# Transformer block: windowed attention, retention and product-key expert retrieval

A Trainium2 kernel in raw Bass, and a series of changes to it. Each change is traced through the code, then its result is given.

The kernel handles 1024 tokens in four groups of two 128-token tiles. For each group `EARLY` computes norms, attention, retention and the output projection and starts the expert lookup, while `LATE` finishes query, keys, top, pick and index for the remaining heads. Retrieval runs in 68 quarters: `pool` gathers `u` and `v` rows into a ring of 12 slots, `dve` forms dot products and part of the weighted sum, and `pe` sums the other `v` rows through diagonal matrices that `act` builds. Inside the group loop `pe`, `act` and `dve` each run a quarter of `retrieve` and then that quarter's share of this group's `LATE` or the next group's `EARLY`, and `hand_over` moves results from the next-group buffers into the current ones. Counting semaphores order the engines against each other; most of their thresholds are computed from the order of `STAGES`, `CHUNKS` and `GATHERS`.

## The inputs

The reference program's inputs, by name, type and shape:

~~~text
x: float32 [1, 1024, 1024]
norm_mix: float32 [1, 1024]
w_in: float32 [1, 1024, 5888]
att_sinks: float32 [1, 8]
w_att_branch: float32 [1, 512, 1024]
w_ret_branch: float32 [1, 1024, 1024]
w_out: float32 [1, 1024, 1024]
norm_ffn: float32 [1, 1024]
peer_w_query: float32 [1, 1024, 2048]
peer_sub_keys_1: float32 [1, 128, 128]
peer_sub_keys_2: float32 [1, 128, 128]
peer_u: float32 [1, 16384, 1024]
peer_v: float32 [1, 16384, 1024]
norm_final: float32 [1024]
~~~

## The kernel

This version passes the check below. Parts that the changes do not touch are left out, as marked.

~~~python
from contextlib import ExitStack
import numpy as np
import concourse.bass as bass
from concourse import mybir
ALU = mybir.AluOpType
ACT = mybir.ActivationFunctionType
AX = mybir.AxisListType
F32 = mybir.dt.float32
U32 = mybir.dt.uint32
P = 128
SEQ, D = 1024, 1024
KD = D // P
GT = 2
GROUPS = SEQ // (P * GT)
HEADS, HD, KVH = 8, 64, 2
RH, RQ, RV = 8, 64, 128
PH, NKEY, TOPK = 8, 128, 16
SLOTS = PH * TOPK
EPS = 1e-6
CW = 512
NEG = -1.0e30
LOWEST = -3.0e38
CHUNKS = [("A0", "in", 0, 512), ("A1", "in", 512, 256), ("QR", "in", 768, 512), ("KR", "in", 1280, 512),
          ("V0", "in", 1792, 512), ("V1", "in", 2304, 512), ("G0", "in", 2816, 512), ("G1", "in", 3328, 512),
          ("WA", "att", 0, 1024), ("GA0", "in", 3840, 512), ("GA1", "in", 4352, 512),
          ("GR0", "in", 4864, 512), ("WR0", "ret", 0, 512), ("GR1", "in", 5376, 512), ("WR1", "ret", 512, 512),
          ("WO0", "out", 0, 512), ("WO1", "out", 512, 512),
          ("WQ0", "query", 0, 512), ("WQ1", "query", 512, 512), ("WQ2", "query", 1024, 512), ("WQ3", "query", 1536, 512)]
CHUNK = {c[0]: n for n, c in enumerate(CHUNKS)}
WBUFS = 2
EARLY_HEADS = 2
EARLY = (
    [("norm", 0, 0), ("norm", 1, 0), ("A0", 0, 0), ("A0", 1, 0), ("A1", 0, 0), ("A1", 1, 0),
     ("QR", 0, 0), ("heads", 0, 0), ("QR", 1, 0), ("score", 0, 0), ("KR", 0, 0), ("turn", 0, 0), ("KR", 1, 0),
     ("mix", 0, 0), ("V", 0, 0), ("V", 1, 0), ("heads", 1, 0), ("V", 0, 1), ("score", 1, 0),
     ("V", 1, 1), ("turn", 1, 0), ("G", 0, 0), ("mix", 1, 0), ("G", 1, 0), ("G", 0, 1),
     ("rheads", 0, 0), ("G", 1, 1), ("rscore", 0, 0), ("WA", 0, 0), ("rmix", 0, 0), ("WA", 0, 1), ("retT", 0, 0),
     ("rheads", 1, 0), ("WA", 1, 0), ("rscore", 1, 0), ("WA", 1, 1), ("rmix", 1, 0), ("GA", 0, 0), ("retT", 1, 0),
     ("GA", 1, 0), ("GA", 0, 1), ("GA", 1, 1)]
    + [(k, t, n) for n in range(2) for k in ("GR", "WR") for t in range(GT)]
    + [("mT", 0, 0), ("mT", 1, 0)]
    + [("WO", t, n) for n in range(2) for t in range(GT)]
    + [("norm2", 0, 0), ("norm2", 1, 0)]
    + [(k, None, h) for h in range(EARLY_HEADS) for k in ("query", "keys", "top", "pick", "index")]
)
LATE = [(k, None, h) for h in range(EARLY_HEADS, PH) for k in ("query", "keys", "top", "pick", "index")]
STAGES = EARLY + LATE
BANKS_OF = dict(norm=2, A0=1, A1=1, QR=1, KR=1, V=1, G=1, heads=2, score=4, turn=4, mix=1, rheads=2,
                rscore=2, rmix=4, retT=2, WA=1, GA=1, GR=1, WR=1, mT=2, WO=1, norm2=2, query=1, keys=1)
FILLS = [(s, i) for s in STAGES for i in range(BANKS_OF.get(s[0], 0))]
FILL = {f: n for n, f in enumerate(FILLS)}
NFILL = len(FILLS)
WORKBANKS = 6
ACT_OF = dict(norm=("rms", "xn"), V=("v",), G=("silu",), heads=("qT", "kT"), score=("probs",), turn=("pT",),
              mix=("attT",), rheads=("kT",), rmix=("rms",), retT=("retT",), WA=("m",), GA=("sig",), GR=("sig",),
              mT=("mT",), norm2=("rms", "hT"), query=("qT",), keys=("scores",), pick=("exp",))
DVE_OF = dict(norm=("rstd", "hT"), A0=("q",), A1=("kv",), QR=("q",), KR=("k",), score=("masked",), turn=("normal",),
              rheads=("kw", "qwT"), rscore=("causal",), rmix=("gated", "state"), GA=("m",), WR=("m",),
              WO=("h",), norm2=("rstd", "hn"), top=("top",), pick=("picks",), index=("index",))
def places(made_in):
    order = [(s, r) for s in STAGES for r in made_in.get(s[0], ())]
    return {k: n for n, k in enumerate(order)}, len(order)
ACT_AT, NACT = places(ACT_OF)
DVE_AT, NDVE = places(DVE_OF)
RING = 12
QN = 4
NH2 = GT * PH
QUARTERS = [(h, q) for h in range(NH2 + 1) for q in range(TOPK // QN)]
PE_SHARE = [12] * 6 + [5] * 8 + [8, 8]
def on_pe(h, k):
    n = PE_SHARE[h]
    return k * n // TOPK != (k + 1) * n // TOPK
def gathers():
    out = []
    for h, q in QUARTERS:
        for k in range(QN * q, QN * q + QN):
            if h < NH2:
                out.append(("u", h, k))
            if h:
                out.append(("v", h - 1, k))
    return out
GATHERS = gathers()
GATHER = {g: n for n, g in enumerate(GATHERS)}
NGATHER = len(GATHERS)
def landed_in(g, n):
    return g * (16 * len(range(n % RING, NGATHER, RING))) + 16 * (n // RING + 1)
def last_tenant(n):
    if n >= RING:
        return n - RING, False
    return max(range(n, NGATHER, RING)), True
def used_counts():
    dve = pe = 0
    out = []
    for kind, h, k in GATHERS:
        if kind == "v" and on_pe(h, k):
            pe += 1
        else:
            dve += 1
        out.append((dve, pe))
    return out, dve, pe
USED, NUSED_DVE, NUSED_PE = used_counts()
V_ROWS = [[(h, k) for h in range(t * PH, (t + 1) * PH) for k in range(TOPK)] for t in range(GT)]
PE_ROWS = [[r for r in V_ROWS[t] if on_pe(*r)] for t in range(GT)]
DVE_ROWS = [[r for r in V_ROWS[t] if not on_pe(*r)] for t in range(GT)]
LATE_FROM, LATE_TO, HAND_0, HAND_1 = 2, 24, 65, 6
def share(stages, first, end):
    at = [len(stages) * (n - first) // (end - first) for n in range(first, end + 1)]
    return {n: stages[at[n - first]:at[n - first + 1]] for n in range(first, end)}
LATE_SHARE = share(LATE, LATE_FROM, LATE_TO)
EARLY_SHARE = share(EARLY, LATE_TO, HAND_0)
C_MASK, C_CAUSAL, C_WQ, C_WK, C_SD, C_ID, C_IOTA = 0, 256, 384, 896, 904, 908, 1036
C_ALL = 1052
ROT_R, ROT_A = 64, 16
T_ALL = 2 * (ROT_R + ROT_A)
def shape_constants():
    f = np.float32
    i = np.arange(P)
    c = np.zeros((P, C_ALL), f)
    diff = (i[:, None] + P) - np.arange(2 * P)[None, :]
    band = (diff >= 0) & (diff < P)
    c[:, C_MASK:C_MASK + 256] = np.where(band, 0.0, NEG)
    mask0 = np.where(band & (np.arange(2 * P)[None, :] >= P), 0.0, NEG).astype(f)
    lg = np.log1p(-np.exp2(-5.0 - np.arange(RH)))
    scale = RQ ** -0.5
    c[:, C_CAUSAL:C_CAUSAL + P] = i[None, :] >= i[:, None]
    for half in range(2):
        for pair in range(4):
            h = 2 * pair + half
# ... lines 129 to 144 left out
    return c, rot, mask0
def is_first(g):
    return isinstance(g, int) and g == 0
def build_block(nc, x, norm_mix, w_in, att_sinks, w_att, w_ret, w_out, norm_ffn, w_query, keys1, keys2,
                peer_u, peer_v, norm_final, const_table, rot_table, mask_table, out):
    with ExitStack() as ctx:
        def sb(name, shape, dt=F32):
            return ctx.enter_context(nc.sbuf_tensor(name, shape, dt))
        def sem(name):
            return ctx.enter_context(nc.semaphore(name))
        work = [ctx.enter_context(nc.psum_tensor(f"work{i}", [P, CW], F32)) for i in range(WORKBANKS)]
        vsum = [ctx.enter_context(nc.psum_tensor(f"vsum{i}", [P, CW], F32)) for i in range(2)]
# ... lines 157 to 206 left out
        hqT = ret_parts[:, 3].rearrange("p (a b) -> p a b", a=4)
        mask_first = hn_cur[:, 0, 0:2 * P]
        key_raw = vacc[:, 0:2 * P].rearrange("p (s k) -> p s k", s=2)
        v_r, g_r = vg[:, 0], vg[:, 1]
        retT = retT_hn[:, :].rearrange("p (k t) -> p k t", k=KD)
        hn = retT_hn[:, :].rearrange("p (t d) -> p t d", t=GT)
        scores = vg[:, :, :, :].rearrange("p a b d -> p (a b d)").rearrange("p (t s k) -> p t s k", t=GT, s=2 * PH)
        cands = vg[:, :, :, :].rearrange("p a b d -> p (a b d)").rearrange("p (t h c) -> p t h c", t=GT, h=PH)
        def col(n, w=1):
            return small[:, n:n + w]
        SS, RMS, RSTD = 0, 2, 4
        MX, NM, RSUM, ESNK, DEN = 8, 16, 24, 32, 40
        SSR, RMSR, RINV, GSUM, GINV = 48, 56, 64, 72, 80
        FSS, FRMS, FRSTD = 96, 98, 100
        consts_landed = sem("consts_landed")
        gains_landed = sem("gains_landed")
        late_consts_landed = sem("late_consts_landed")
        set_up = sem("set_up")
        keys_turned = sem("keys_turned")
        keys_kept = sem("keys_kept")
        x_landed = [sem(f"x_landed{t}") for t in range(GT)]
        w_landed = [sem(f"w_landed{b}") for b in range(WBUFS)]
        filled = sem("filled")
        drained = [sem(f"drained{b}") for b in range(WORKBANKS)]
        act_made = sem("act_made")
        dve_made = sem("dve_made")
        act_step = [sem("act_early_step"), sem("act_late_step")]
        dve_step = [sem("dve_early_step"), sem("dve_late_step")]
        row_landed = [sem(f"row_landed{b}") for b in range(RING)]
        used_dve = sem("used_dve")
        used_pe = sem("used_pe")
        gelu_made = sem("gelu_made")
        coef_made = sem("coef_made")
        diag_made = sem("diag_made")
        acc_made = sem("acc_made")
        fin_rms = sem("fin_rms")
        out_made = sem("out_made")
# ... lines 244 to 247 left out
        def act_count(g, stage, result):
            return g * NACT + ACT_AT[(stage, result)] + 1
        def dve_count(g, stage, result):
            return g * NDVE + DVE_AT[(stage, result)] + 1
        def fill_count(g, stage, i=0):
            return g * NFILL + FILL[(stage, i)] + 1
        def bank_of(stage, i=0):
            b = FILL[(stage, i)] % WORKBANKS
            return work[b], drained[b]
        def drain_count(g, stage, i=0):
            n = FILL[(stage, i)]
            return g * len(range(n % WORKBANKS, NFILL, WORKBANKS)) + n // WORKBANKS + 1
        def chunk(name):
            b = CHUNK[name] % WBUFS
            return wbuf[:, b], w_landed[b]
        def chunk_count(g, name):
            n = CHUNK[name]
            return g * (16 * len(range(n % WBUFS, len(CHUNKS), WBUFS))) + 16 * (n // WBUFS + 1)
        W_DRAM = {"in": w_in, "att": w_att, "ret": w_ret, "out": w_out, "query": w_query}
        PER_TILE = 4
        NACC = GT * PER_TILE
        ACC_READ = [t * PER_TILE + 2 for t in range(GT)]
        LAST_USE = {}
        for s in STAGES:
            kind, t, n = s
            name = {"A0": "A0", "A1": "A1", "QR": "QR", "KR": "KR", "WA": "WA"}.get(kind)
            if kind in ("V", "G", "GA", "GR", "WR", "WO"):
                name = f"{kind}{n}"
            if kind == "query":
                name = f"WQ{n // 2}"
            if name:
                LAST_USE[name] = s
        block = ctx.enter_context(nc.Block())
        @block.sync
        def _(sp):
            def loads(g):
                for t in range(GT):
                    if not is_first(g):
                        sp.wait_ge(handed_act, (g - 1) * GT + t + 1)
                    r0 = g * (GT * P) + t * P
                    sp.dma_start(xh[:, t], x[bass.ds(r0, P), :]).then_inc(x_landed[t], 16)
                    sp.dma_start(rot[:, t], rot_table[bass.ds(r0, P), :]).then_inc(x_landed[t], 16)
                    if is_first(g) and t == 0:
                        sp.dma_start(const[:], const_table).then_inc(consts_landed, 16)
                for n, (name, which, c0, cw) in enumerate(CHUNKS):
                    buffer, landed = chunk(name)
                    if n >= WBUFS:
                        last = LAST_USE[CHUNKS[n - WBUFS][0]]
                        sp.wait_ge(filled, fill_count(g, last, BANKS_OF[last[0]] - 1))
                    elif not is_first(g):
                        last = LAST_USE[CHUNKS[max(range(n, len(CHUNKS), WBUFS))][0]]
                        sp.wait_ge(filled, fill_count(g - 1, last, BANKS_OF[last[0]] - 1))
                    src = W_DRAM[which].rearrange("(k p) n -> p k n", p=P)[:, :, c0:c0 + cw]
                    dst = buffer.rearrange("p k n -> p (k n)")[:, 0:src.shape[1] * cw].rearrange(
                        "p (k n) -> p k n", n=cw)
                    sp.dma_start(dst, src).then_inc(landed, 16)
            loads(0)
            with sp.Fori(0, GROUPS - 1) as r:
                loads(r + 1)
        @block.gpsimd
        def _(pool):
            pool.dma_start(gain_mix[:], norm_mix.rearrange("a (k p) -> p (a k)", p=P),
                           allow_slow_non_contiguous=True).then_inc(gains_landed, 16)
            pool.memset(eps_t[:], EPS).then_inc(set_up, 1)
            pool.memset(va[:, 0], 0.0).then_inc(set_up, 1)
            pool.memset(kTa[:, 0:P], 0.0).then_inc(set_up, 1)
            pool.memset(state[:], 0.0).then_inc(set_up, 1)
            pool.dma_start(mask_first, mask_table).then_inc(late_consts_landed, 16)
            pool.dma_start(sinks[:], att_sinks[0].partition_broadcast(P)).then_inc(late_consts_landed, 16)
            for half, keys in enumerate((keys1, keys2)):
                pool.dma_start(key_raw[:, half], keys).then_inc(late_consts_landed, 16)
            pool.dma_start(gain_ffn[:], norm_ffn[0].partition_broadcast(P)).then_inc(late_consts_landed, 16)
            pool.dma_start(gain_fin[:], norm_final.partition_broadcast(P)).then_inc(late_consts_landed, 16)
            def retrieve(g):
                for n, (kind, h, k) in enumerate(GATHERS):
                    t, head = h // PH, h % PH
                    if kind == "u" and k == 0:
                        if head < EARLY_HEADS:
                            pool.wait_ge(handed_dve, g * GT + t + 1)
                            pool.sem_inc(passed, 1)
                        else:
                            pool.wait_ge(dve_made, g * NDVE + DVE_AT[(("index", None, head), "index")] + 1)
                            pool.sem_inc(passed, 1)
                    m, of_last = last_tenant(n)
                    before = g if of_last else g + 1
                    dve, pe = USED[m]
                    kind_m, h_m, k_m = GATHERS[m]
                    if kind_m == "v" and on_pe(h_m, k_m):
                        pool.wait_ge(used_pe, before * NUSED_PE + pe)
                        pool.sem_inc(passed, 1)
                    else:
                        pool.wait_ge(used_dve, before * NUSED_DVE + dve)
                        pool.sem_inc(passed, 1)
                    slot = (h % PH) * TOPK + k
                    pool.indirect_dma_start(
                        rows[:, n % RING], None, (peer_u if kind == "u" else peer_v),
                        bass.IndirectOffsetOnAxis(ap=index_cur[:, h // PH, slot:slot + 1], axis=0),
                    ).then_inc(row_landed[n % RING], 16)
            with pool.Fori(0, GROUPS) as r:
                retrieve(r)
        @block.tensor
        def _(pe):
            def turn(dst, src):
                return pe.transpose(dst, src, ident)
            def project(g, stage, weights, lhs, steps, c0=0, cw=CW):
                bank, free = bank_of(stage)
                pe.wait_ge(free, drain_count(g, stage))
                for k in range(steps):
                    last = pe.matmul(bank[:, 0:cw], lhs[:, k], weights[:, k, c0:c0 + cw],
                                     start=(k == 0), stop=(k == steps - 1))
                last.then_inc(filled, 1)
            def front(g, stage):
# ... lines 360 to 383 left out
                elif kind == "heads":
                    pe.wait_ge(dve_made, dve_count(g, ("A0", t, 0), "q"))
                    bank, free = bank_of(stage, 0)
                    pe.wait_ge(free, drain_count(g, stage, 0))
# ... lines 388 to 392 left out
                    pe.wait_ge(free, drain_count(g, stage, 1))
                    turn(bank[:, 0:P], ka[:, t]).then_inc(filled, 1)
                elif kind == "score":
                    pe.wait_ge(act_made, act_count(g, ("heads", t, 0), "kT"))
# ... lines 397 to 416 left out
                elif kind == "mix":
                    pe.wait_ge(act_made, act_count(g, ("turn", t, 0), "pT"))
                    bank, free = bank_of(stage)
                    pe.wait_ge(free, drain_count(g, stage))
# ... lines 421 to 517 left out
                elif kind == "keys":
                    pe.wait_ge(act_made, act_count(g, ("query", None, n), "qT"))
                    if is_first(g) and n == 0:
                        pe.wait_ge(keys_kept, 1)
                    bank, free = bank_of(stage)
                    pe.wait_ge(free, drain_count(g, stage))
# ... lines 524 to 529 left out
            def retrieve(g, h, q):
                if not h:
                    return
                h -= 1
                t = h // PH
                for k in range(QN * q, QN * q + QN):
                    if not on_pe(h, k):
                        continue
                    n = GATHER[("v", h, k)]
                    pes = USED[n][1]
                    pe.wait_ge(diag_made, g * NUSED_PE + pes)
                    pe.wait_ge(row_landed[n % RING], landed_in(g, n))
                    first, final = (h, k) == PE_ROWS[t][0], (h, k) == PE_ROWS[t][-1]
                    if first:
                        pe.wait_ge(acc_made, (g + 1) * NACC + ACC_READ[0] if t else g * NACC + ACC_READ[GT - 1])
                    for j in range(2):
                        last = pe.matmul(vsum[j][:, :], diag[:, (pes - 1) % 4], rows[:, n % RING, j * CW:(j + 1) * CW],
                                         start=first, stop=final)
                    last.then_inc(used_pe, 1)
            for free in drained:
                pe.sem_inc(free, 1)
            pe.sem_inc(used_pe, NUSED_PE)
            pe.wait_ge(consts_landed, 16)
            for stage in EARLY:
                if stage == ("A0", 0, 0):
                    pe.wait_ge(late_consts_landed, 16 * 6)
                    for half in range(2):
                        last = turn(vsum[0][:, half * P:(half + 1) * P], key_raw[:, half])
                    last.then_inc(keys_turned, 1)
                front(0, stage)
            with pe.Fori(0, GROUPS - 1) as r:
                for n, (h, q) in enumerate(QUARTERS):
                    retrieve(r, h, q)
                    for stage in LATE_SHARE.get(n, ()):
                        front(r, stage)
                    for stage in EARLY_SHARE.get(n, ()):
                        front(r + 1, stage)
            for n, (h, q) in enumerate(QUARTERS):
                retrieve(GROUPS - 1, h, q)
                for stage in LATE_SHARE.get(n, ()):
                    front(GROUPS - 1, stage)
        @block.scalar
        def _(act):
            steps = [0]
            per_group = [None, 16]
            part_now = [0]
            def start_steps(which):
                steps[0], part_now[0] = 0, which
            def end_late():
                act.sem_inc(act_step[1], per_group[1] - steps[0])
            def step_sem():
                return act_step[part_now[0]]
            def next_step(g):
                steps[0] += 1
                return (0 if is_first(g) else g * per_group[part_now[0]]) + steps[0]
            def drain_to(g, stage, i, dst, func=ACT.Copy, view=None):
                act.wait_ge(filled, fill_count(g, stage, i))
                bank, free = bank_of(stage, i)
                src = bank[:, :] if view is None else view(bank)
                act.activation(dst, src, func).then_inc(step_sem(), 1)
                act.wait_ge(step_sem(), next_step(g))
                act.sem_inc(free, 1)
            def front(g, stage):
                kind, t, n = stage
                toks = slice(t * P, t * P + P) if t is not None else None
                if kind == "norm":
# ... lines 596 to 604 left out
                    act.wait_ge(dve_made, dve_count(g, stage, "rstd"))
                    act.activation(hn[:, t], xh[:, t], ACT.Copy, scale=col(RSTD + t)).then_inc(act_made, 1)
                elif kind == "V":
                    if not is_first(g):
# ... lines 609 to 631 left out
                elif kind == "mix":
                    drain_to(g, stage, 0, attT[:, :, toks], view=lambda b: b[:, :].rearrange("p (k q) -> p k q", k=4))
                    if t == GT - 1:
                        act.activation(kTa[:, 0:P], kTa[:, GT * P:(GT + 1) * P], ACT.Copy).then_inc(step_sem(), 1)
                        act.wait_ge(step_sem(), next_step(g))
                        act.activation(va[:, 0], va[:, GT], ACT.Copy).then_inc(step_sem(), 1)
                        act.wait_ge(step_sem(), next_step(g))
                    act.sem_inc(act_made, 1)
# ... lines 640 to 679 left out
                elif kind == "query":
                    if n:
                        act.wait_ge(filled, fill_count(g, ("keys", None, n - 1)))
                    drain_to(g, stage, 0, pqT[:, :, :].rearrange("p a b -> p (a b)"))
                    act.sem_inc(act_made, 1)
# ... lines 685 to 691 left out
            def retrieve(g, h, q):
                if h and q == 0:
                    hp = h - 1
                    n = GATHER[("u", hp, TOPK - 1)]
                    act.wait_ge(used_dve, (g + 1) * NUSED_DVE + USED[n][0])
                    act.activation(dots[:, hp % 2], dots[:, hp % 2], ACT.Gelu).then_inc(gelu_made, 1)
                if h:
                    hp = h - 1
                    t = hp // PH
                    for k in range(QN * q, QN * q + QN):
                        if not on_pe(hp, k):
                            continue
                        n = GATHER[("v", hp, k)]
                        pes = USED[n][1]
                        act.wait_ge(coef_made, g * NH2 + hp + 1)
                        act.wait_ge(used_pe, (g + 1) * NUSED_PE + pes - 4)
                        act.activation(diag[:, (pes - 1) % 4], ident, ACT.Copy,
                                       scale=coef[:, hp % 2, k:k + 1]).then_inc(diag_made, 1)
                    if hp % PH == PH - 1 and q == TOPK // QN - 1:
                        act.wait_ge(acc_made, (g + 1) * NACC + t * PER_TILE + 3)
                        act.activation(vacc[:], h_cur[:, t], ACT.Square, accum_out=col(FSS)).then_inc(fin_rms, 1)
                        act.wait_ge(fin_rms, g * (2 * GT) + 2 * t + 1)
                        act.activation(col(FRMS), col(FSS), ACT.Sqrt, bias=eps_t[:, 0:1],
                                       scale=1.0 / D).then_inc(fin_rms, 1)
                        act.wait_ge(out_made, g * GT + t + 1)
                        act.dma_start(out[bass.ds(g * (GT * P) + t * P, P), :], h_cur[:, t]).then_inc(out_stored[t], 16)
            def hand_over(g, t):
                if not is_first(g):
                    act.wait_ge(out_stored[t], g * 16)
                act.wait_ge(dve_made, dve_count(g, ("WO", t, 1), "h"))
                act.activation(h_cur[:, t], xh[:, t], ACT.Copy).then_inc(handed_act, 1)
            start_steps(0)
            for stage in EARLY:
                if stage == ("V", 0, 0):
                    act.wait_ge(keys_turned, 1)
                    act.activation(keyT[:, :, :].rearrange("p a b -> p (a b)"), vsum[0][:, 0:2 * P],
                                   ACT.Copy).then_inc(keys_kept, 1)
                front(0, stage)
            per_group[0] = steps[0]
            hand_over(0, 0)
            with act.Fori(0, GROUPS - 1) as r:
                start_steps(1)
                for n, (h, q) in enumerate(QUARTERS):
                    if n == HAND_0:
                        assert steps[0] == per_group[0]
                        hand_over(r + 1, 0)
                    retrieve(r, h, q)
                    if n == HAND_1:
                        hand_over(r, 1)
                    for stage in LATE_SHARE.get(n, ()):
                        front(r, stage)
                    if n == LATE_TO - 1:
                        end_late()
                        start_steps(0)
# ... lines 746 to 757 left out
        def _(dve):
# ... lines 759 to 761 left out
            def start_steps(which):
                steps[0], part_now[0] = 0, which
            def end_late():
                dve.sem_inc(dve_step[1], per_group[1] - steps[0])
            def step_sem():
                return dve_step[part_now[0]]
            def next_step(g):
                steps[0] += 1
                return (0 if is_first(g) else g * per_group[part_now[0]]) + steps[0]
            def sixteen_largest(g, jobs):
                for step in range(5):
# ... lines 773 to 785 left out
                    if step < 4:
                        dve.sem_inc(passed, 1)
            def rotate(g, bank, free, dst, src, cos, sin, tmp, rest=None):
                w = src.shape[-1] // 2
                lo, hi = (slice(None),) * (len(src.shape) - 1) + (slice(0, w),), \
# ... lines 791 to 800 left out
            def front(g, stage):
                kind, t, n = stage
                toks = slice(t * P, t * P + P) if t is not None else None
                if kind == "norm":
                    dve.wait_ge(act_made, act_count(g, stage, "rms"))
                    dve.reciprocal(col(RSTD + t), col(RMS + t)).then_inc(dve_made, 1)
                    if t == 0:
                        if not is_first(g):
                            dve.wait_ge(filled, (g - 1) * NFILL + FILL[(("query", None, PH - 1), 0)] + 1)
                    for i in range(2):
                        dve.wait_ge(filled, fill_count(g, stage, i))
# ... lines 812 to 861 left out
                elif kind in ("QR", "KR"):
# ... lines 863 to 867 left out
                    tmp = spare[:, :].rearrange("p (h d) -> p h d", h=RH)
                    if kind == "QR" and t == 0:
                        if not is_first(g):
                            dve.wait_ge(filled, (g - 1) * NFILL + FILL[(("mT", GT - 1, 0), 1)] + 1)
                    cs = rot[:, t, 0:64].unsqueeze(1).to_broadcast([P, RH, ROT_R])
                    sn = rot[:, t, 64:128].unsqueeze(1).to_broadcast([P, RH, ROT_R])
                    dve.tensor_tensor(tmp[:, :, 0:32], s[:, :, 32:64], sn[:, :, 0:32], ALU.mult)
                    dve.tensor_tensor(tmp[:, :, 32:64], s[:, :, 0:32], sn[:, :, 32:64], ALU.mult)
                    dve.tensor_tensor(o, s, cs, ALU.mult).then_inc(step_sem(), 1)
                    dve.wait_ge(step_sem(), next_step(g))
                    dve.tensor_tensor(o, o, tmp, ALU.add).then_inc(step_sem(), 1)
                    dve.wait_ge(step_sem(), next_step(g))
                    dve.sem_inc(free, 1)
                    dve.sem_inc(dve_made, 1)
                elif kind == "score":
                    mask = mask_first if is_first(g) and t == 0 else const[:, C_MASK:C_MASK + 256]
                    if is_first(g) and t == 0:
                        dve.wait_ge(late_consts_landed, 16 * 6)
                    for i in range(4):
                        dve.wait_ge(filled, fill_count(g, stage, i))
                        bank, free = bank_of(stage, i)
                        dve.scalar_tensor_tensor(
                            out=probs[:, 2 * i:2 * i + 2], in0=bank[:, :].rearrange("p (h k) -> p h k", h=2),
                            scalar=HD ** -0.5, in1=mask.unsqueeze(1).to_broadcast([P, 2, 2 * P]),
                            op0=ALU.mult, op1=ALU.add).then_inc(step_sem(), 1)
                        dve.wait_ge(step_sem(), next_step(g))
                        dve.sem_inc(free, 1)
                    dve.tensor_reduce(col(MX, HEADS), probs[:], AX.X, ALU.max).then_inc(step_sem(), 1)
                    dve.wait_ge(step_sem(), next_step(g))
                    dve.tensor_tensor(col(MX, HEADS), col(MX, HEADS), sinks[:], ALU.max).then_inc(step_sem(), 1)
                    dve.wait_ge(step_sem(), next_step(g))
                    dve.tensor_tensor(col(ESNK, HEADS), sinks[:], col(MX, HEADS), ALU.subtract)
                    dve.tensor_scalar(col(NM, HEADS), col(MX, HEADS), -1.0, None, ALU.mult).then_inc(step_sem(), 1)
                    dve.wait_ge(step_sem(), next_step(g))
                    dve.sem_inc(dve_made, 1)
                elif kind == "turn":
                    dve.wait_ge(act_made, act_count(g, ("score", t, 0), "probs"))
                    dve.tensor_tensor(col(DEN, HEADS), col(RSUM, HEADS), col(ESNK, HEADS), ALU.add).then_inc(step_sem(), 1)
# ... lines 906 to 927 left out
                elif kind == "rscore":
                    for c in range(2):
                        dve.wait_ge(filled, fill_count(g, stage, c))
                        bank, free = bank_of(stage, c)
                        dve.tensor_tensor(causal[:, 4 * c:4 * c + 4],
                                                 bank[:, :].rearrange("p (a b) -> p a b", a=4),
                                                 const[:, C_CAUSAL:C_CAUSAL + P].unsqueeze(1).to_broadcast([P, 4, P]), ALU.mult).then_inc(step_sem(), 1)
                        dve.wait_ge(step_sem(), next_step(g))
                        dve.sem_inc(free, 1)
# ... lines 937 to 1002 left out
                elif kind == "top":
                    dve.wait_ge(act_made, g * NACT + ACT_AT[(("keys", None, n), "scores")] + 1)
                    dve.sem_inc(passed, 1)
                    sixteen_largest(g, [(scores[:, tt, 2 * n + half], top_v[:, tt, half], top_i[:, tt, half])
# ... lines 1007 to 1021 left out
                elif kind == "index":
# ... lines 1023 to 1036 left out
                    dve.tensor_tensor(
                        hot_s, part[:, :, :, :].rearrange("p w t s -> p (w t s)").unsqueeze(2).to_broadcast(
                            [P, 2 * both, TOPK]),
                        const[:, C_IOTA:C_IOTA + 16].unsqueeze(1).to_broadcast([P, 2 * both, TOPK]), ALU.is_equal).then_inc(step_sem(), 1)
                    dve.wait_ge(step_sem(), next_step(g))
                    dve.tensor_tensor(
# ... lines 1043 to 1047 left out
                    dve.scalar_tensor_tensor(out=index[:, :, slots], in0=sel[:, 0], scalar=float(NKEY), in1=sel[:, 1],
                                             op0=ALU.mult, op1=ALU.add)
                    dve.wait_ge(act_made, act_count(g, ("pick", None, n), "exp"))
                    dve.tensor_reduce(col(GSUM, GT), expg[:], AX.X, ALU.add).then_inc(step_sem(), 1)
                    dve.wait_ge(step_sem(), next_step(g))
# ... lines 1053 to 1058 left out
            def retrieve(g, h, q):
                for k in range(QN * q, QN * q + QN):
                    if h < NH2:
                        n = GATHER[("u", h, k)]
                        t = h // PH
                        dve.wait_ge(row_landed[n % RING], landed_in(g, n))
                        dve.tensor_tensor_reduce(out=rows[:, n % RING], in0=rows[:, n % RING], in1=hn_cur[:, t],
                                                 scale=1.0, scalar=0.0, op0=ALU.mult, op1=ALU.add,
                                                 accum_out=dots[:, h % 2, k:k + 1]).then_inc(used_dve, 1)
                    if not h:
                        continue
                    hp = h - 1
                    t, s0 = hp // PH, (hp % PH) * TOPK
                    if k == 0:
                        dve.wait_ge(gelu_made, g * NH2 + hp + 1)
                        dve.tensor_tensor(coef[:, hp % 2], dots[:, hp % 2],
                                          gate_cur[:, t, s0:s0 + TOPK], ALU.mult).then_inc(coef_made, 1)
                    if on_pe(hp, k):
                        continue
                    n = GATHER[("v", hp, k)]
                    number = DVE_ROWS[t].index((hp, k))
                    dve.wait_ge(row_landed[n % RING], landed_in(g, n))
                    c = coef[:, hp % 2, k:k + 1]
                    if number == 0:
                        dve.wait_ge(coef_made, g * NH2 + hp + 1)
                        ins = dve.tensor_scalar(vacc[:], rows[:, n % RING], c, None, ALU.mult)
                    else:
                        prev = GATHER[("v", *DVE_ROWS[t][number - 1])]
                        dve.wait_ge(used_dve, (g + 1) * NUSED_DVE + USED[prev][0])
                        if DVE_ROWS[t][number - 1][0] != hp:
                            dve.wait_ge(coef_made, g * NH2 + hp + 1)
                        ins = dve.scalar_tensor_tensor(out=vacc[:], in0=rows[:, n % RING], scalar=c, in1=vacc[:],
                                                       op0=ALU.mult, op1=ALU.add)
                    ins.then_inc(used_dve, 1)
                if h and (h - 1) % PH == PH - 1 and q == TOPK // QN - 1:
                    t = (h - 1) // PH
                    base = (g + 1) * NACC + t * PER_TILE
                    dve.wait_ge(used_dve, (g + 1) * NUSED_DVE + USED[GATHER[("v", *DVE_ROWS[t][-1])]][0])
                    pes = USED[GATHER[("v", *PE_ROWS[t][-1])]][1]
                    dve.wait_ge(used_pe, (g + 1) * NUSED_PE + pes)
                    dve.tensor_tensor(vacc[:, 0:CW], vacc[:, 0:CW], vsum[0][:, :], ALU.add).then_inc(acc_made, 1)
                    dve.tensor_tensor(vacc[:, CW:D], vacc[:, CW:D], vsum[1][:, :], ALU.add).then_inc(acc_made, 1)
                    dve.wait_ge(acc_made, base + 2)
                    dve.wait_ge(handed_act, g * GT + GT)
                    dve.tensor_tensor(h_cur[:, t], h_cur[:, t], vacc[:], ALU.add).then_inc(acc_made, 1)
                    dve.wait_ge(fin_rms, g * (2 * GT) + 2 * t + 2)
                    dve.reciprocal(col(FRSTD), col(FRMS)).then_inc(acc_made, 1)
                    dve.wait_ge(acc_made, base + 4)
                    dve.scalar_tensor_tensor(out=h_cur[:, t], in0=h_cur[:, t], scalar=col(FRSTD), in1=gain_fin[:],
                                             op0=ALU.mult, op1=ALU.mult).then_inc(out_made, 1)
            def hand_over(g, t):
                early = slice(0, EARLY_HEADS * TOPK)
                last_dve, last_pe = GATHER[("v", *DVE_ROWS[t][-1])], GATHER[("v", *PE_ROWS[t][-1])]
                if not is_first(g):
                    dve.wait_ge(used_pe, g * NUSED_PE + USED[last_pe][1])
                if not is_first(g):
                    dve.wait_ge(used_dve, g * NUSED_DVE + USED[last_dve][0])
                dve.wait_ge(dve_made, g * NDVE + DVE_AT[(("index", None, EARLY_HEADS - 1), "index")] + 1)
                dve.tensor_copy(index_cur[:, t, early], index_next[:, t])
                dve.tensor_copy(gate_cur[:, t, early], gate_next[:, t])
                dve.tensor_copy(hn_cur[:, t], hn[:, t]).then_inc(handed_dve, 1)
                dve.wait_ge(handed_dve, g * GT + t + 1)
            dve.sem_inc(used_dve, NUSED_DVE)
            dve.sem_inc(acc_made, NACC)
            dve.wait_ge(consts_landed, 16)
            dve.wait_ge(gains_landed, 16)
            dve.wait_ge(set_up, 4)
            start_steps(0)
            for stage in EARLY:
                front(0, stage)
            per_group[0] = steps[0]
            hand_over(0, 0)
            with dve.Fori(0, GROUPS - 1) as r:
                start_steps(1)
                for n, (h, q) in enumerate(QUARTERS):
                    if n == HAND_0:
                        assert steps[0] == per_group[0]
                        hand_over(r + 1, 0)
                    retrieve(r, h, q)
                    if n == HAND_1:
                        hand_over(r, 1)
                    for stage in LATE_SHARE.get(n, ()):
                        front(r, stage)
                    if n == LATE_TO - 1:
# ... lines 1143 to 1153 left out
_INS = ["x", "norm_mix", "w_in", "att_sinks", "w_att_branch", "w_ret_branch", "w_out", "norm_ffn", "peer_w_query",
        "peer_sub_keys_1", "peer_sub_keys_2", "peer_u", "peer_v", "norm_final"]
def kernel(**inputs):
# ... lines 1157 to 1162 left out
    for name in _INS:
# ... lines 1164 to 1167 left out
        aps[name] = nc.dram_tensor(f"in_{name}", a.shape, _mybir.dt.from_np(a.dtype), kind="ExternalInput").ap()
    const_table, rot_table, mask_table = shape_constants()
    for name, a in (("const_table", const_table), ("rot_table", rot_table), ("mask_table", mask_table)):
        arrays[f"in_{name}"] = a
        aps[name] = nc.dram_tensor(f"in_{name}", a.shape, _mybir.dt.from_np(a.dtype), kind="ExternalInput").ap()
    out = nc.dram_tensor("out_0", (SEQ, D), _mybir.dt.float32, kind="ExternalOutput").ap()
# ... lines 1174 to 1177 left out
~~~

## The check

Each version is built for the chip and then run in the instruction-level simulator with its race detector on. The run must end, and the outputs must be finite and agree with the reference within bounds. A version can fail by a data race (a PSUM bank conflict among them), a semaphore race, a deadlock, NaN or inf, wrong values, a read of memory that it has not written, or a refusal by the build. The simulator fills memory that was never written with NaN and refuses most reads of bytes that still belong to an earlier tile.

## Change 1, to the kernel above

~~~diff
--- before.py
+++ after.py
@@ -66,7 +66,7 @@
 QN = 4
 NH2 = GT * PH
 QUARTERS = [(h, q) for h in range(NH2 + 1) for q in range(TOPK // QN)]
-PE_SHARE = [12] * 6 + [5] * 8 + [8, 8]
+PE_SHARE = [11, 12, 12, 12, 10] + [7] * 11
 def on_pe(h, k):
     n = PE_SHARE[h]
     return k * n // TOPK != (k + 1) * n // TOPK
@@ -102,7 +102,7 @@
 V_ROWS = [[(h, k) for h in range(t * PH, (t + 1) * PH) for k in range(TOPK)] for t in range(GT)]
 PE_ROWS = [[r for r in V_ROWS[t] if on_pe(*r)] for t in range(GT)]
 DVE_ROWS = [[r for r in V_ROWS[t] if not on_pe(*r)] for t in range(GT)]
-LATE_FROM, LATE_TO, HAND_0, HAND_1 = 2, 24, 65, 6
+LATE_FROM, LATE_TO, HAND_0, HAND_1 = 2, 20, 63, 6
 def share(stages, first, end):
     at = [len(stages) * (n - first) // (end - first) for n in range(first, end + 1)]
     return {n: stages[at[n - first]:at[n - first + 1]] for n in range(first, end)}
@@ -219,8 +219,6 @@
         SSR, RMSR, RINV, GSUM, GINV = 48, 56, 64, 72, 80
         FSS, FRMS, FRSTD = 96, 98, 100
         consts_landed = sem("consts_landed")
-        gains_landed = sem("gains_landed")
-        late_consts_landed = sem("late_consts_landed")
         set_up = sem("set_up")
         keys_turned = sem("keys_turned")
         keys_kept = sem("keys_kept")
@@ -280,6 +278,14 @@
         block = ctx.enter_context(nc.Block())
         @block.sync
         def _(sp):
+            sp.dma_start(const[:], const_table).then_inc(consts_landed, 16)
+            sp.dma_start(mask_first, mask_table).then_inc(consts_landed, 16)
+            sp.dma_start(gain_mix[:], norm_mix.rearrange("a (k p) -> p (a k)", p=P), allow_slow_non_contiguous=True).then_inc(consts_landed, 16)
+            for t in range(2):
+                sp.dma_start(key_raw[:, t], (keys1, keys2)[t]).then_inc(consts_landed, 16)
+            sp.dma_start(sinks[:], att_sinks[0].partition_broadcast(P)).then_inc(consts_landed, 16)
+            sp.dma_start(gain_ffn[:], norm_ffn[0].partition_broadcast(P)).then_inc(consts_landed, 16)
+            sp.dma_start(gain_fin[:], norm_final.partition_broadcast(P)).then_inc(consts_landed, 16)
             def loads(g):
                 for t in range(GT):
                     if not is_first(g):
@@ -287,8 +293,6 @@
                     r0 = g * (GT * P) + t * P
                     sp.dma_start(xh[:, t], x[bass.ds(r0, P), :]).then_inc(x_landed[t], 16)
                     sp.dma_start(rot[:, t], rot_table[bass.ds(r0, P), :]).then_inc(x_landed[t], 16)
-                    if is_first(g) and t == 0:
-                        sp.dma_start(const[:], const_table).then_inc(consts_landed, 16)
                 for n, (name, which, c0, cw) in enumerate(CHUNKS):
                     buffer, landed = chunk(name)
                     if n >= WBUFS:
@@ -306,18 +310,10 @@
                 loads(r + 1)
         @block.gpsimd
         def _(pool):
-            pool.dma_start(gain_mix[:], norm_mix.rearrange("a (k p) -> p (a k)", p=P),
-                           allow_slow_non_contiguous=True).then_inc(gains_landed, 16)
             pool.memset(eps_t[:], EPS).then_inc(set_up, 1)
             pool.memset(va[:, 0], 0.0).then_inc(set_up, 1)
             pool.memset(kTa[:, 0:P], 0.0).then_inc(set_up, 1)
             pool.memset(state[:], 0.0).then_inc(set_up, 1)
-            pool.dma_start(mask_first, mask_table).then_inc(late_consts_landed, 16)
-            pool.dma_start(sinks[:], att_sinks[0].partition_broadcast(P)).then_inc(late_consts_landed, 16)
-            for half, keys in enumerate((keys1, keys2)):
-                pool.dma_start(key_raw[:, half], keys).then_inc(late_consts_landed, 16)
-            pool.dma_start(gain_ffn[:], norm_ffn[0].partition_broadcast(P)).then_inc(late_consts_landed, 16)
-            pool.dma_start(gain_fin[:], norm_final.partition_broadcast(P)).then_inc(late_consts_landed, 16)
             def retrieve(g):
                 for n, (kind, h, k) in enumerate(GATHERS):
                     t, head = h // PH, h % PH
@@ -549,13 +545,11 @@
             for free in drained:
                 pe.sem_inc(free, 1)
             pe.sem_inc(used_pe, NUSED_PE)
-            pe.wait_ge(consts_landed, 16)
+            pe.wait_ge(consts_landed, 16 * 8)
+            for half in range(2):
+                last = turn(vsum[0][:, half * P:(half + 1) * P], key_raw[:, half])
+            last.then_inc(keys_turned, 1)
             for stage in EARLY:
-                if stage == ("A0", 0, 0):
-                    pe.wait_ge(late_consts_landed, 16 * 6)
-                    for half in range(2):
-                        last = turn(vsum[0][:, half * P:(half + 1) * P], key_raw[:, half])
-                    last.then_inc(keys_turned, 1)
                 front(0, stage)
             with pe.Fori(0, GROUPS - 1) as r:
                 for n, (h, q) in enumerate(QUARTERS):
@@ -881,8 +875,6 @@
                     dve.sem_inc(dve_made, 1)
                 elif kind == "score":
                     mask = mask_first if is_first(g) and t == 0 else const[:, C_MASK:C_MASK + 256]
-                    if is_first(g) and t == 0:
-                        dve.wait_ge(late_consts_landed, 16 * 6)
                     for i in range(4):
                         dve.wait_ge(filled, fill_count(g, stage, i))
                         bank, free = bank_of(stage, i)
@@ -1120,8 +1112,7 @@
                 dve.wait_ge(handed_dve, g * GT + t + 1)
             dve.sem_inc(used_dve, NUSED_DVE)
             dve.sem_inc(acc_made, NACC)
-            dve.wait_ge(consts_landed, 16)
-            dve.wait_ge(gains_landed, 16)
+            dve.wait_ge(consts_landed, 16 * 8)
             dve.wait_ge(set_up, 4)
             start_steps(0)
             for stage in EARLY:
~~~

The change loads all constants from `sp` on `consts_landed`, turns the keys before `EARLY`, and alters `PE_SHARE`, `LATE_TO` and `HAND_0`. Two things are to be checked: whether the `16 * 8` waits of `pe` and `dve` cover every reader of the constants, and whether `retrieve`, `front` and `hand_over` keep satisfiable waits and intact buffers under the new row split and quarter schedule.

`sp` first issues eight transfers: `const`, `mask_first`, `gain_mix`, two halves of `key_raw`, `sinks`, `gain_ffn`, `gain_fin`. Each adds 16 to `consts_landed`, so `16 * 8` is the whole sum; the Trainium skill ("DMA: Bandwidth & Descriptors") states that only the full count shows the data landed. `pe` waits for it before turning `key_raw`, and `dve` before its first stage. `act` copies the keys after `keys_turned` and scales `ident` after `coef_made`, which both follow those waits.

The 30 late stages fill quarters 2 to 19. The `index` of heads 2 to 7 falls in quarters 4, 7, 10, 13, 16 and 19; their rows are awaited from 8, 12, 16, 20, 24 and 28. `EARLY` ends in quarter 62, before `HAND_0`, and tile 0 finished retrieval in quarter 35.

`PE_SHARE` sums to 134, so a new group's first `diag` slot last served row 133, while its own `used_pe` wait reaches only row 131. `act` has already passed quarter 67's `acc_made` wait, which `dve` satisfies after all 134 rows are used.

Verdict: it passes the check.

Result: the version passed the check.

## Change 2, to the kernel above

~~~diff
--- before.py
+++ after.py
@@ -28,7 +28,7 @@
           ("WQ0", "query", 0, 512), ("WQ1", "query", 512, 512), ("WQ2", "query", 1024, 512), ("WQ3", "query", 1536, 512)]
 CHUNK = {c[0]: n for n, c in enumerate(CHUNKS)}
 WBUFS = 2
-EARLY_HEADS = 2
+EARLY_HEADS = 1
 EARLY = (
     [("norm", 0, 0), ("norm", 1, 0), ("A0", 0, 0), ("A0", 1, 0), ("A1", 0, 0), ("A1", 1, 0),
      ("QR", 0, 0), ("heads", 0, 0), ("QR", 1, 0), ("score", 0, 0), ("KR", 0, 0), ("turn", 0, 0), ("KR", 1, 0),
@@ -41,9 +41,12 @@
     + [("mT", 0, 0), ("mT", 1, 0)]
     + [("WO", t, n) for n in range(2) for t in range(GT)]
     + [("norm2", 0, 0), ("norm2", 1, 0)]
-    + [(k, None, h) for h in range(EARLY_HEADS) for k in ("query", "keys", "top", "pick", "index")]
+    + [("query", None, 0), ("keys", None, 0), ("query", None, 1), ("keys", None, 1)]
+    + [("top", None, 0), ("pick", None, 0), ("index", None, 0)]
 )
-LATE = [(k, None, h) for h in range(EARLY_HEADS, PH) for k in ("query", "keys", "top", "pick", "index")]
+TOP_OF_HEAD_1 = [("top", None, 1), ("pick", None, 1), ("index", None, 1)]
+LATE_HEADS = [(k, None, h) for h in range(2, PH) for k in ("query", "keys", "top", "pick", "index")]
+LATE = TOP_OF_HEAD_1 + LATE_HEADS
 STAGES = EARLY + LATE
 BANKS_OF = dict(norm=2, A0=1, A1=1, QR=1, KR=1, V=1, G=1, heads=2, score=4, turn=4, mix=1, rheads=2,
                 rscore=2, rmix=4, retT=2, WA=1, GA=1, GR=1, WR=1, mT=2, WO=1, norm2=2, query=1, keys=1)
@@ -106,7 +109,7 @@
 def share(stages, first, end):
     at = [len(stages) * (n - first) // (end - first) for n in range(first, end + 1)]
     return {n: stages[at[n - first]:at[n - first + 1]] for n in range(first, end)}
-LATE_SHARE = share(LATE, LATE_FROM, LATE_TO)
+LATE_SHARE = {0: TOP_OF_HEAD_1, **share(LATE_HEADS, LATE_FROM, LATE_TO)}
 EARLY_SHARE = share(EARLY, LATE_TO, HAND_0)
 C_MASK, C_CAUSAL, C_WQ, C_WK, C_SD, C_ID, C_IOTA = 0, 256, 384, 896, 904, 908, 1036
 C_ALL = 1052
~~~

The change makes head 1's query and keys early stages, and runs its top, pick and index late in quarter 0, with `EARLY_HEADS` at 1. Two things are to be checked: whether head 1's entries reach `index_cur` and `gate_cur` before their readers and after the previous group's, and whether head 1's `scores` in `vg` survive until its `top` stage.

With `EARLY_HEADS` at 1, `hand_over` copies only slots 0 to 15, and head 1's gathers take the branch that waits for `dve_made` at head 1's `index`. That stage runs in quarter 0, after `retrieve(r, 0, 0)`, which needs only four `u` rows of head 0. Head 1's rows are first awaited in quarter 4, so the entries arrive in time.

The previous group's last use of these slots is the `v` rows of head 9, in quarters 40 to 43. In quarter 67 `dve` waits on `used_dve` and `used_pe` for the last rows of tile 1, so those gathers have all landed and been used. `dve` itself reads `gate_cur`, earlier in its program, and the `used_dve` wait covers those reads.

`scores` and `cands` are views of `vg` that both give head `n` the same 256 values per tile: scores 2n and 2n+1. Head 0's work therefore stays in its own 256, and the `keys` stages of heads 2 to 7 use others. `v_r` and `g_r` share `vg`, but the next group's `V` and `G` start only in quarters 33 and 37. Head 1's `top` in quarter 0 reads intact scores.

Verdict: it passes the check.

Result: the version passed the check.

## Change 3, on top of change 2

~~~diff
--- before.py
+++ after.py
@@ -109,7 +109,7 @@
 def share(stages, first, end):
     at = [len(stages) * (n - first) // (end - first) for n in range(first, end + 1)]
     return {n: stages[at[n - first]:at[n - first + 1]] for n in range(first, end)}
-LATE_SHARE = {0: TOP_OF_HEAD_1, **share(LATE_HEADS, LATE_FROM, LATE_TO)}
+LATE_SHARE = share(LATE, LATE_FROM, LATE_TO)
 EARLY_SHARE = share(EARLY, LATE_TO, HAND_0)
 C_MASK, C_CAUSAL, C_WQ, C_WK, C_SD, C_ID, C_IOTA = 0, 256, 384, 896, 904, 908, 1036
 C_ALL = 1052
~~~

The change spreads head 1's top, pick and index with the other late stages over quarters `LATE_FROM` to `LATE_TO`, instead of placing them in quarter 0. Two things are to be checked: whether `dve` finishes head 1's `index` before its `retrieve` in quarter 4 awaits that head's rows, and whether each later head's `index` likewise precedes the quarter that first awaits its rows.

`LATE` has 33 stages, three for head 1 and thirty for heads 2 to 7, and `share` spreads them over 22 quarters with boundaries `33 * j // 22`: 0, 1, 3, 4, 6, 7 and so on. Head 1's top is stage 0, in quarter 2; its pick and index are stages 1 and 2, in quarter 3. `dve` runs a quarter's stages after that quarter's `retrieve`, so `index` completes before `retrieve(r, 1, 0)` in quarter 4. Quarter 3 itself awaits only head 0's `u` rows, which `pool` issues before it waits for head 1. `act` and `pe` have no retrieval work while `h` is 0, so the pick stage is not held up.

For a later head `h`, `index` is stage `5h - 3`. Heads 2 to 7 give stages 7, 12, 17, 22, 27 and 32, in quarters 7, 10, 13, 17, 20 and 23. Their rows are awaited from quarters 8, 12, 16, 20, 24 and 28, each later. `pool` waits for a head only at its first `u` row, when all rows of earlier quarters are issued, so every wait can be met.

Verdict: it passes the check.

Result: the version passed the check.

## Change 4, to the kernel above

~~~diff
--- before.py
+++ after.py
@@ -28,7 +28,7 @@
           ("WQ0", "query", 0, 512), ("WQ1", "query", 512, 512), ("WQ2", "query", 1024, 512), ("WQ3", "query", 1536, 512)]
 CHUNK = {c[0]: n for n, c in enumerate(CHUNKS)}
 WBUFS = 2
-EARLY_HEADS = 2
+EARLY_HEADS = 1
 EARLY = (
     [("norm", 0, 0), ("norm", 1, 0), ("A0", 0, 0), ("A0", 1, 0), ("A1", 0, 0), ("A1", 1, 0),
      ("QR", 0, 0), ("heads", 0, 0), ("QR", 1, 0), ("score", 0, 0), ("KR", 0, 0), ("turn", 0, 0), ("KR", 1, 0),
~~~

The change sets `EARLY_HEADS` to 1, so all five stages of head 1 move from `EARLY` to the front of `LATE`. Two things are to be checked: whether `dve` runs each late head's `index` before the `retrieve` quarter that awaits that head's `u` rows in `row_landed`, and whether seven late heads fit the step budget `per_group[1]` that `end_late` fills up.

`LATE` now holds 35 stages over quarters 2 to 23, with boundaries `35 * j // 22`: 0, 1, 3, 4, 6. Head 1's query falls in quarter 2, its keys and top in quarter 3, its pick in quarter 4 and its index in quarter 5. `dve` runs `retrieve` before the stages of each quarter.

In group 0 `dve` leaves `EARLY` with `dve_made` at 45, and head 1's top makes it 46. In quarter 4, `retrieve(r, 1, 0)` awaits `u` row 0 of head 1, gather 16, which is the second tenant of ring slot 4 and needs `row_landed[4]` at 32; gather 4 has left it at 16. `pool` does not issue gather 16, because for a head not below `EARLY_HEADS` it first waits for `dve_made` at that head's `index`, count 48. Counts 47 and 48 are the pick of quarter 4 and the index of quarter 5, both behind `dve`'s blocked `retrieve`. `dve` waits for `pool` and `pool` for `dve`.

The step budget is filled up by `end_late` only at the end of quarter 23, which execution never reaches.

Verdict: it deadlocks.

Result: the version deadlocked.

~~~text
DeadlockException: Deadlock detected!
simulate(): machine quiescent with 7 timeline(s) still parked — deadlock:
  Core 0: DVE waits for PL, PL waits for DVE.
  The program has branches, so an instruction said to be still to come may never run.
  Core 0: DVE is stuck at I-10270 (CustomDveAnt, kernel.py:1065): row_landed4 (Sem127) is 16 and must be >= 32. PL I-288 (DMACopy, kernel.py:342) adds 16 on each pass of its loop, and PL is stuck in that loop at I-375; 42 more instructions would add to it.
  Core 0: PL is stuck at I-375 (EventSemaphore, just after kernel.py:342): dve_made (Sem118) is 46 and must be >= 48. DVE I-10268 (EventSemaphore, just before kernel.py:1065) adds 1 on each pass of its loop, and DVE is stuck in that loop at I-10270; 86 more instructions would add to it.
[cut]
~~~
